# A change to a kernel

A Trainium2 kernel in Tile. Each change is traced through the code before it is run; then its result is given, and at the end why.

## The inputs

From the reference program:

~~~python
D_MODEL = 1024
BATCH = 1
SEQ = 1024
DEPTH = 1
HEAD_DIM = 64
CONV_HEADS = 4
ATTN_HEADS = 8
SGU_HEADS = 4
CONV_W = CONV_HEADS * HEAD_DIM
ATTN_W = ATTN_HEADS * HEAD_DIM
SGU_W = SGU_HEADS * HEAD_DIM
D_MIX = CONV_W + ATTN_W + SGU_W
D_IN_PROJ = 3 * CONV_W + 3 * ATTN_W + 2 * SGU_W
CONV_WIDTH = 3
Q_BLOCK = 128
CHUNK = 128
D_FF = 4 * D_MODEL
PLE_DIM = 256
EPS = 1e-6
kernel_name = "hybrid_conv_stickbreak_sgu_block"
_drawn_inputs = setup_inputs
def setup_inputs(seed: int = 0) -> dict:
    key = jax.random.key(seed)
    ks = jax.random.split(key, 17)
    def nrm(k, shape, scale):
        return jax.random.normal(k, shape, jnp.float32) * scale
    def gain(k, shape):
        return 1.0 + 0.05 * jax.random.normal(k, shape, jnp.float32)
    return {
        "x": nrm(ks[0], (BATCH, SEQ, D_MODEL), 1.0),
        "p": nrm(ks[1], (DEPTH, BATCH, SEQ, PLE_DIM), 1.0),
        "norm1_g": gain(ks[2], (DEPTH, D_MODEL)),
        "w_in": nrm(ks[3], (DEPTH, D_MODEL, D_IN_PROJ), D_MODEL ** -0.5),
        "conv_w": nrm(ks[4], (DEPTH, CONV_WIDTH, CONV_W), CONV_WIDTH ** -0.5),
        "q_norm_g": gain(ks[5], (DEPTH, HEAD_DIM)),
        "k_norm_g": gain(ks[6], (DEPTH, HEAD_DIM)),
        "sgu_norm_g": gain(ks[7], (DEPTH, SGU_W)),
        "sgu_w": nrm(ks[8], (DEPTH, SGU_HEADS, CHUNK, CHUNK), CHUNK ** -0.5),
        "sgu_b": gain(ks[9], (DEPTH, SGU_HEADS, CHUNK)),
        "w_out": nrm(ks[10], (DEPTH, D_MIX, D_MODEL), D_MIX ** -0.5),
        "norm2_g": gain(ks[11], (DEPTH, D_MODEL)),
        "w_ff1": nrm(ks[12], (DEPTH, D_MODEL, D_FF), D_MODEL ** -0.5),
        "w_ff2": nrm(ks[13], (DEPTH, D_FF, D_MODEL), D_FF ** -0.5),
        "norm3_g": gain(ks[14], (DEPTH, D_MODEL)),
        "w_ple_gate": nrm(ks[15], (DEPTH, D_MODEL, D_MODEL), D_MODEL ** -0.5),
        "w_ple_proj": nrm(ks[16], (DEPTH, PLE_DIM, D_MODEL), PLE_DIM ** -0.5),
    }
def setup_inputs(seed=0):
    import zlib
    import numpy as np
    out = dict(_drawn_inputs(seed))
    spreads = {}
    factors = {'q_norm_g': 5.839, 'k_norm_g': 5.822, 'sgu_norm_g': 5.89, 'sgu_b': 4.35, 'norm3_g': 35.417}
    for name, (base, spread) in spreads.items():
        noise = np.random.default_rng([zlib.crc32(name.encode()), seed]).standard_normal(out[name].shape)
        drawn = base * np.exp(spread * noise) if base else spread * noise
        out[name] = __import__('jax').numpy.asarray(drawn.astype(out[name].dtype))
    for name, factor in factors.items():
        out[name] = (out[name] * factor).astype(out[name].dtype)
    return out
~~~

## The kernel

This version passes the check below.

~~~python
from contextlib import ExitStack
import concourse.bass as bass
import concourse.tile as tile
from concourse import mybir
from concourse._compat import with_exitstack
F32 = mybir.dt.float32
F32R = mybir.dt.float32r
AF = mybir.ActivationFunctionType
ALU = mybir.AluOpType
AX = mybir.AxisListType
P = 128
T = 1024
D = 1024
KT = D // P
HT = 512
HD = 64
PLE = 256
NCH = 4
EPS = 1e-6
STAGES = 7
WBUFS = 20
SLOTS = 56
WARM = 8
UNITS = [(0, 3), (3, 3), (6, 2)]
@with_exitstack
def hybrid_block(ctx: ExitStack, tc: tile.TileContext, a: dict):
    nc = tc.nc
    PSUM = bass.MemoryType.PSUM
    const = ctx.enter_context(tc.tile_pool(name="const", bufs=1))
    wp = ctx.enter_context(tc.tile_pool(name="wp", bufs=WBUFS))
    stp = ctx.enter_context(tc.tile_pool(name="stp", bufs=STAGES))
    sp = ctx.enter_context(tc.tile_pool(name="sp", bufs=SLOTS))
    tp = ctx.enter_context(tc.tile_pool(name="tp", bufs=6))
    small = ctx.enter_context(tc.tile_pool(name="small", bufs=4))
    dram = ctx.enter_context(tc.tile_pool(name="dram", bufs=1, space=bass.MemoryType.DRAM))
    ps_mm = ctx.enter_context(tc.tile_pool(name="ps_mm", bufs=2, space=PSUM))
    ps_z = ctx.enter_context(tc.tile_pool(name="ps_z", bufs=2, space=PSUM))
    ps_tr = ctx.enter_context(tc.tile_pool(name="ps_tr", bufs=3, space=PSUM))
    ps_av = ctx.enter_context(tc.tile_pool(name="ps_av", bufs=1, space=PSUM))
    n_of = [0]
    def name(s):
        n_of[0] += 1
        return f"{s}_{n_of[0]}"
    def slot(s, dt=F32, shape=(P, HT)):
        return sp.tile(list(shape), dt, tag="slot", name=name(s))
    def stage(src, cols=HT, queue=nc.sync):
        t = stp.tile([P, HT], F32, tag="stage", name=name("stage"))[:, :cols]
        queue.dma_start(t, src)
        return t
    def pair(s, shape=(P, HT)):
        return slot(s + "_hi", F32R, shape), slot(s + "_lo", F32R, shape)
    def halves(s, dt=F32, shape=(P, HT)):
        return [slot(s, dt, shape) for _ in range(2)]
    def tmp(s, dt=F32, shape=(P, HT)):
        return tp.tile(list(shape), dt, tag="tmp", name=name(s))
    def half_tmp(s, dt=F32):
        return tp.tile([P, 256], dt, tag="half", name=name(s), bufs=3)
    def bank(pool, s):
        return pool.tile([P, HT], F32, tag=pool.name, name=name(s))
    av_bank = bank(ps_av, "av")
    av_of, turn_of = [0], [0]
    def wide_bank(s):
        turn_of[0] ^= 1
        return bank((ps_mm, ps_z)[turn_of[0]], s)
    half = [slice(0, HT), slice(HT, T)]
    def block(t):
        return t // 4, slice(t % 4 * P, (t % 4 + 1) * P)
    ones = const.tile([P, P], F32, name="ones")
    nc.gpsimd.memset(ones, 1.0)
    warm = bank(ps_tr, "warm")
    for _ in range(WARM):
        nc.tensor.matmul(warm[:, :P], ones, ones, start=True, stop=True)
    ident = const.tile([P, P], F32, name="ident")
    nc.gpsimd.memset(ident, 0.0)
    nc.gpsimd.affine_select(out=ident, in_=ident, pattern=[[-1, P]], base=0,
                            channel_multiplier=1, compare_op=ALU.not_equal, fill=1.0)
    mhalf = const.tile([P, 8], F32, name="mhalf")
    nc.gpsimd.memset(mhalf, -0.5)
    def load_const(key, shape):
        t = const.tile(list(shape), F32, name=f"c_{key}")
        nc.gpsimd.dma_start(t, a[key])
        return t
    g1 = load_const("g1", [P, KT])
    g2 = load_const("g2", [P, KT])
    g3 = load_const("g3", [P, KT])
    gq = load_const("gq", [P, 1])
    gk = load_const("gk", [P, 1])
    def split(src, hi, lo, scale=None, low=nc.vector):
        if scale is None:
            nc.scalar.copy(hi, src)
            low.tensor_tensor(out=lo, in0=src, in1=hi, op=ALU.subtract)
        else:
            nc.scalar.activation(hi, src, AF.Copy, scale=scale)
            nc.vector.scalar_tensor_tensor(out=lo, in0=src, scalar=scale, in1=hi,
                                           op0=ALU.mult, op1=ALU.subtract)
    def load_w(src, cols, low=nc.vector):
        st = stage(src, cols)
        hi = wp.tile([P, 384], F32R, tag="w", name=name("whi"))
        lo = wp.tile([P, 384], F32R, tag="w", name=name("wlo"))
        split(st, hi[:, :cols], lo[:, :cols], low=low)
        return hi, lo
    def load_units(src):
        out = []
        for u0, n in UNITS:
            hi, lo = load_w(src[:, u0 * P:(u0 + n) * P], n * P)
            out += [(hi[:, i * P:(i + 1) * P], lo[:, i * P:(i + 1) * P]) for i in range(n)]
        return out
    def product(ps, terms, first=True, last=True):
        for i, ((lh, ll), (rh, rl)) in enumerate(terms):
            nc.tensor.matmul(ps, lh, rh, start=first and i == 0, stop=False)
            nc.tensor.matmul(ps, lh, rl, start=False, stop=False)
            nc.tensor.matmul(ps, ll, rh, start=False, stop=last and i == len(terms) - 1)
    def cols(parts, sl):
        return parts[0][:, sl], parts[1][:, sl]
    def power_mhalf(out, in_, n):
        nc.gpsimd.tensor_tensor(out=out, in0=in_, in1=mhalf[:, :n], op=ALU.pow)
    def square_sum(acc, src, first, eng=nc.gpsimd):
        if first:
            nc.scalar.activation(acc, src, AF.Square)
        else:
            sq = tmp("sq")
            nc.scalar.activation(sq, src, AF.Square)
            eng.tensor_tensor(out=acc, in0=acc, in1=sq, op=ALU.add)
    def mean_square(acc, s):
        ps = bank(ps_tr, "ms_ps")
        for t in range(4):
            nc.tensor.matmul(ps[:, 2 * t:2 * t + 2], acc[:, t * P:(t + 1) * P], ones[:, :2],
                             start=True, stop=True)
        ms = small.tile([P, 4], F32, tag=f"ms{s}", name=name("ms"), bufs=1)
        nc.vector.tensor_scalar(out=ms, in0=ps.rearrange("p (t two) -> p t two", two=2)[:, :4, 0],
                                scalar1=1.0 / D, scalar2=EPS, op0=ALU.mult, op1=ALU.add)
        r = small.tile([P, 4], F32, tag=f"r{s}", name=name("r"), bufs=1)
        power_mhalf(r, ms, 4)
        return ms, r
    def spread(r, R):
        diag = slot("diag", shape=(P, 4, P))
        nc.vector.tensor_tensor(
            out=diag, in0=ident.unsqueeze(1).broadcast_to([P, 4, P]),
            in1=r.unsqueeze(2).broadcast_to([P, 4, P]), op=ALU.mult)
        ps = bank(ps_tr, "R_ps")
        nc.tensor.matmul(ps, ones, diag.rearrange("p t c -> p (t c)"), start=True, stop=True)
        nc.scalar.copy(R, ps)
        return R
    def root_spread(acc, s, R):
        return spread(mean_square(acc, s)[1], R)
    S1 = halves("S1")
    xn = [[None, None] for _ in range(KT)]
    ms1e, r1, r1h = [], [], []
    def normalize(h):
        for k in range(KT):
            xt = stage(a["xT"][k * P:(k + 1) * P, half[h]])
            xn[k][h] = pair("xn")
            split(xt, *xn[k][h], scale=g1[:, k:k + 1])
            square_sum(S1[h], xt, k == 0, nc.vector)
            yield 1
    def root(h):
        ms, r = mean_square(S1[h], f"1{h}")
        r1h.append(r)
        nc.vector.tensor_scalar_mul(ms, ms, EPS)
        for t in range(4):
            ms1e.append(ms[:, t:t + 1])
            r1.append(r[:, t:t + 1])
    attn_scope = ExitStack()
    at = attn_scope.enter_context(tc.tile_pool(name="at", bufs=2))
    lo_p, hi_p = slice(0, HD), slice(HD, P)
    emitted, waiting = [0], []
    def later(units, piece):
        waiting.append((emitted[0] + units, piece))
    def stream(*gens):
        for g in gens:
            for units in g:
                emitted[0] += units
                yield units
                while waiting and waiting[0][0] <= emitted[0]:
                    units = waiting.pop(0)[1]()
                    emitted[0] += units
                    yield units
        while waiting:
            yield waiting.pop(0)[1]()
    def take(gen, units):
        while units > 0:
            got = next(gen, None)
            if got is None:
                return
            units -= got
            yield got
    def weave(first, first_total, second, second_total):
        done = [0, 0]
        while True:
            if done[0] * second_total <= done[1] * first_total:
                got = next(first, None)
                if got is None:
                    return
                done[0] += got
            else:
                done[1] += next(second, 1000)
    heads = {}
    y_dram = dram.tile([6, 2, P, HT], F32, name="y_dram")
    def project(pr):
        wk = [load_w(a["w_qkv"][pr, k], 384, nc.gpsimd if pr and k % 2 == 0 else nc.vector)
              for k in range(KT)]
        QS = [[None, None], [None, None]]
        KH = [[None, None], [None, None]]
        KL = [None, None]
        V = [None] * 4
        low_q = [None, None]
        heads[pr] = QS, KH, KL, V, low_q
        for t in range(KT):
            th, ts = block(t)
            if t % 4 == 0:
                KL[th] = slot("KL", F32R)
                KH[0][th] = slot("KH", F32R)
                QS[0][th] = slot("QS", F32R)
                low_q[th] = slot("q_lo", F32R)
                QS[1][th] = slot("QS", F32R)
                KH[1][th] = slot("KH", F32R)
            ps = bank(ps_mm, "qkv_ps")[:, :384]
            for k0 in range(0, KT, 2):
                product(ps, [(cols(xn[k][th], ts), wk[k]) for k in (k0, k0 + 1)],
                        k0 == 0, k0 == KT - 2)
                yield 18
            sq = half_tmp("qk_sq")
            nc.scalar.activation(sq, ps[:, :256], AF.Square)
            ss = small.tile([P, 4], F32, tag="ss", name=name("ss"))
            nc.vector.tensor_reduce(out=ss, in_=sq.rearrange("p (h d) -> p h d", d=HD),
                                    axis=AX.X, op=ALU.add)
            nc.vector.tensor_scalar(out=ss, in0=ss, scalar1=1.0 / HD, scalar2=ms1e[t],
                                    op0=ALU.mult, op1=ALU.add)
            rs = small.tile([P, 4], F32, tag="rs", name=name("rs"))
            power_mhalf(rs, ss, 4)
            if t % 2 == 0:
                qk = tp.tile([P, 2, 256], F32, tag="qk", name=name("qk"), bufs=2)
            nc.vector.tensor_tensor(
                out=qk[:, t % 2].rearrange("p (h d) -> p h d", d=HD),
                in0=ps[:, :256].rearrange("p (h d) -> p h d", d=HD),
                in1=rs.unsqueeze(2).broadcast_to([P, 4, HD]), op=ALU.mult)
            if t % 2 == 0:
                V[t // 2] = slot("V", F32R, (P, 2, 2, 2, HD))
            v = V[t // 2][:, t % 2]
            split(ps[:, 256:].rearrange("p (h d) -> p h d", d=HD), v[:, :, 0], v[:, :, 1], scale=r1[t])
            if t % 2 == 1:
                later(72, lambda t=t, qk=qk: turn_qk(heads[pr], t, qk))
    def turn_qk(head, t, qk):
        QS, KH, KL, _, low_q = head
        th = t // 4
        tr = bank(ps_tr, "qk_tr")
        for i in range(2):
            for j in range(2):
                o = j * 256 + i * P
                nc.tensor.transpose(tr[:, o:o + P], qk[:, i, j * P:(j + 1) * P], ident)
        ws = slice((t % 4 - 1) * P, (t % 4 + 1) * P)
        split(tr[:, :256], QS[0][th][:, ws], low_q[th][:, ws], scale=gq)
        split(tr[:, 256:], KH[0][th][:, ws], KL[th][:, ws], scale=gk)
        if t % 4 == 3:
            nc.scalar.copy(KH[1][th][hi_p], KH[0][th][hi_p])
            nc.scalar.copy(KH[1][th][lo_p], KH[0][th][hi_p])
            nc.scalar.copy(KH[0][th][hi_p], KH[0][th][lo_p])
            nc.vector.tensor_copy(QS[1][th][hi_p], QS[0][th][hi_p])
            nc.vector.tensor_copy(QS[1][th][lo_p], low_q[th][hi_p])
            nc.vector.tensor_copy(QS[0][th][hi_p], low_q[th][lo_p])
        return 8
    PROJECT = KT * 72 + 32
    def attend(pr):
        QS, KH, KL, V, _ = heads[pr]
        yb = halves("y_b")
        weights = {}
        def stick(hh, g):
            own = slice(hh * HD, (hh + 1) * HD)
            weights[hh, g] = []
            for t in (2 * g, 2 * g + 1):
                W = (t + 1) * P
                th, ts = block(t)
                diag = slice(t * P, W)
                rem = at.tile([P, T], F32, tag="rem", name=name("rem"), bufs=3)
                wt = at.tile([P, T], F32, tag="wt", name=name("wt"), bufs=4)
                for kh in reversed(range(th + 1)):
                    n = min(HT, W - kh * HT)
                    ks = slice(kh * HT, kh * HT + n)
                    z = bank(ps_z, "z")[:, :n]
                    nc.tensor.matmul(z, QS[hh][th][:, ts], KH[hh][kh][:, :n],
                                     start=True, stop=False)
                    nc.tensor.matmul(z, QS[hh][th][own, ts], KL[kh][own, :n],
                                     start=False, stop=True)
                    nc.scalar.activation(rem[:, ks], z, AF.Sigmoid, scale=-HD ** -0.5)
                    nc.scalar.activation(wt[:, ks], z, AF.Sigmoid, scale=HD ** -0.5)
                for buf, fill in ((rem, 1.0), (wt, 0.0)):
                    nc.gpsimd.affine_select(
                        out=buf[:, diag], in_=buf[:, diag], pattern=[[-1, P]], base=0,
                        channel_multiplier=1, compare_op=ALU.is_gt, fill=fill)
                back = rem[:, :W][:, ::-1]
                nc.vector.tensor_tensor_scan(out=back, data0=back, data1=back, initial=1.0,
                                             op0=ALU.mult, op1=ALU.bypass)
                (nc.vector if t in (3, 5, 7) else nc.gpsimd).tensor_tensor(
                    out=wt[:, :W - 1], in0=wt[:, :W - 1], in1=rem[:, 1:W], op=ALU.mult)
                weights[hh, g].append(wt)
                yield 2 * (t + 1) + 10
        def gather(hh, g):
            own = slice(hh * HD, (hh + 1) * HD)
            wts = weights.pop((hh, g))
            av_of[0] ^= 1
            av = av_bank[:, av_of[0] * 256:(av_of[0] + 1) * 256]
            def turn(j):
                tr = bank(ps_tr, "w_tr")
                n = 0
                parts = []
                for kb in (2 * j, 2 * j + 1):
                    first = 0 if kb <= 2 * g else 1
                    parts.append((kb, n, first))
                    for i in range(first, 2):
                        nc.tensor.transpose(tr[:, n:n + P], wts[i][:, kb * P:(kb + 1) * P], ident)
                        n += P
                hi, lo = tmp("wT_hi", F32R), tmp("wT_lo", F32R)
                split(tr[:, :n], hi[:, :n], lo[:, :n])
                return parts, hi, lo, n // P
            turned = []
            for j in range(-2, g + 1):
                if j + 2 <= g:
                    turned.append(turn(j + 2))
                    yield 2 * turned[-1][3] + 10
                if j < 0:
                    continue
                parts, hi, lo, _ = turned.pop(0)
                for kb, o, first in parts:
                    m = 256 - first * P
                    lhs = V[kb // 2][:, kb % 2, hh].rearrange("p two d -> p (two d)")
                    for part in (hi, lo):
                        nc.tensor.matmul(av[:, first * P:], lhs, part[:, o:o + m],
                                         start=kb == 0 and part is hi,
                                         stop=kb == 2 * g + 1 and part is lo)
                yield 8
            low = half_tmp("av_lo")
            nc.scalar.copy(low[:HD], av[HD:])
            nc.vector.tensor_tensor(out=yb[g // 2][own, (g % 2) * 256:(g % 2 + 1) * 256],
                                    in0=av[:HD], in1=low[:HD], op=ALU.add)
            if hh == 1 and g % 2 == 0:
                nc.sync.dma_start(y_dram[pr, g // 2], yb[g // 2])
        steps = [(0, g) for g in range(4)] + [(1, g) for g in reversed(range(4))]
        yield from stick(*steps[0])
        for i, step in enumerate(steps):
            if i + 1 < len(steps):
                yield from stick(*steps[i + 1])
            yield from gather(*step)
    ATTEND = 2 * (72 + 8 * 10 + 72 + 10 * 10 + 80)
    gs_b = const.tile([P, 256], F32, name="gs_b")
    nc.gpsimd.dma_start(gs_b, a["sgu_g"].partition_broadcast(P))
    sgb = load_const("sgu_b", [P, 4])
    cw = load_const("conv_w", [P, 2, 3])
    def gating():
        wsT = slot("wsT", shape=(P, 4, P))
        nc.sync.dma_start(wsT, a["sgu_wT"])
        nc.gpsimd.affine_select(out=wsT, in_=wsT, pattern=[[0, 4], [1, P]], base=0,
                                channel_multiplier=-1, compare_op=ALU.is_ge, fill=0.0)
        ws = pair("ws", (P, 4, P))
        split(wsT, *ws)
        wk = vu_parts
        def mix(th, vp, vu):
            turned = [slot("y_c") for _ in range(2)]
            for j in range(2):
                ps = bank(ps_tr, "sv").rearrange("p (g n) -> p g n", g=2)
                yc = tmp("yc", shape=(P, 4, 2, HD))
                for i in range(2):
                    g = 2 * j + i
                    product(ps[:, i], [((ws[0][:, g], ws[1][:, g]), (vp[0][:, g], vp[1][:, g]))])
                    for c in range(2):
                        nc.vector.scalar_tensor_tensor(
                            out=yc[:, 2 * c:2 * c + 2, i],
                            in0=ps[:, i, c * P:(c + 1) * P].rearrange("p (t e) -> p t e", e=HD),
                            scalar=sgb[:, g:g + 1], in1=vu[c][:, :, 256 + g * HD:256 + (g + 1) * HD],
                            op0=ALU.add, op1=ALU.mult)
                later(30 + 20 * j, lambda j=j, yc=yc: turn_c(th, j, yc, turned[j]))
            return 24
        def turn_c(th, j, yc, y):
            tr = bank(ps_tr, "c_tr")
            for t in range(4):
                nc.tensor.transpose(tr[:, t * P:(t + 1) * P],
                                    yc[:, t].rearrange("p g e -> p (g e)"), ident)
            nc.scalar.copy(y, tr)
            nc.sync.dma_start(y_dram[4 + j, th], y)
            return 8
        for t in range(KT):
            th, ts = block(t)
            ps = wide_bank("vu_ps")
            for k in range(KT):
                product(ps, [(cols(xn[k][th], ts), wk[k])], k == 0, k == KT - 1)
                yield 12
            if t % 4 == 0:
                root(th)
                yield 1
            if t % 4 == 0:
                vp = [at.tile([P, 4, 4 * HD], F32R, tag="rem", name=name("vn"), bufs=3)
                      for _ in range(2)]
                vus = []
            if t % 2 == 0:
                vus.append(at.tile([P, 2, HT], F32, tag="wt", name=name("vu"), bufs=4))
            vu = vus[-1][:, t % 2]
            nc.scalar.activation(vu, ps, AF.Gelu, scale=r1[t])
            v = vu[:, :256]
            v4 = v.rearrange("p (g e) -> p g e", e=HD)
            sq = half_tmp("v_sq")
            nc.scalar.activation(sq, v, AF.Square)
            ss = small.tile([P, 4], F32, tag="vss", name=name("vss"))
            nc.vector.tensor_reduce(out=ss, in_=sq.rearrange("p (g e) -> p g e", e=HD),
                                    axis=AX.X, op=ALU.add)
            nc.vector.tensor_scalar(out=ss, in0=ss, scalar1=1.0 / HD, scalar2=EPS,
                                    op0=ALU.mult, op1=ALU.add)
            rs = small.tile([P, 4], F32, tag="vrs", name=name("vrs"))
            power_mhalf(rs, ss, 4)
            nc.vector.tensor_tensor(out=v4, in0=v4, in1=rs.unsqueeze(2).broadcast_to([P, 4, HD]),
                                    op=ALU.mult)
            nc.vector.tensor_tensor(out=v, in0=v, in1=gs_b, op=ALU.mult)
            here = slice(t % 4 * HD, (t % 4 + 1) * HD)
            split(v4, vp[0][:, :, here], vp[1][:, :, here])
            if t % 4 == 3:
                later(250, lambda th=th, vp=vp, vu=vus: mix(th, vp, vu))
    y_a = []
    def convolve():
        R1 = [spread(r, slot("R1")) for r in r1h]
        yield 32
        for i in range(2):
            u = halves("cv_u")
            acc = halves("cv_acc")
            y_a.append(acc)
            for which in ("c", "h", "b"):
                wu = load_units(a["w_conv"]["chb".index(which) * 2 + i])
                for h in range(2):
                    ps = bank(ps_mm, "cv_ps")
                    for k in range(KT):
                        product(ps, [(wu[k], xn[k][h])], k == 0, k == KT - 1)
                        yield 12
                    if which == "c":
                        nc.vector.tensor_tensor(out=u[h], in0=ps, in1=R1[h], op=ALU.mult)
                    elif which == "h":
                        nc.vector.tensor_tensor(out=u[h], in0=ps, in1=u[h], op=ALU.mult)
                        nc.gpsimd.tensor_tensor(out=u[h], in0=u[h], in1=R1[h], op=ALU.mult)
                        nc.scalar.activation(acc[h], u[h], AF.Copy, scale=cw[:, i, 2:3])
                        for back in (1, 2):
                            w = cw[:, i, 2 - back:3 - back]
                            spans = [(u[h][:, :HT - back], acc[h][:, back:])]
                            if h:
                                spans.append((u[0][:, HT - back:], acc[1][:, :back]))
                            for src, dst in spans:
                                nc.vector.scalar_tensor_tensor(out=dst, in0=src, scalar=w, in1=dst,
                                                               op0=ALU.mult, op1=ALU.add)
                        nc.gpsimd.tensor_tensor(out=acc[h], in0=acc[h], in1=R1[h], op=ALU.mult)
                    else:
                        nc.vector.tensor_tensor(out=acc[h], in0=ps, in1=acc[h], op=ALU.mult)
    CONVOLVE = 6 * 2 * KT * 12
    pp_dram = dram.tile([KT, P, T], F32, name="pp_dram")
    p_parts = [[None, None], [None, None]]
    wple = []
    for h in range(2):
        for k in range(2):
            st = stage(a["pT"][k * P:(k + 1) * P, half[h]])
            if h == 0:
                wple.append([load_w(a["w_ple_proj"][k * P:(k + 1) * P, :384], 384)])
            p_parts[k][h] = pair("p")
            split(st, *p_parts[k][h])
    for c0, n in UNITS[1:]:
        for k in range(2):
            wple[k].append(load_w(a["w_ple_proj"][k * P:(k + 1) * P, c0 * P:(c0 + n) * P], n * P))
    vu_parts = []
    first_half = normalize(0)
    for n in range(KT):
        next(first_half)
        st = stage(a["w_vu"][n])
        vu_parts.append(pair("vu"))
        split(st, *vu_parts[n])
        pp = at.tile([P, T], F32, tag="wt", name=name("pp"), bufs=4)
        for h in range(2):
            ps = wide_bank("pp_ps")
            product(ps, [(cols(wple[k][n // 3], slice(n % 3 * P, (n % 3 + 1) * P)), p_parts[k][h])
                         for k in range(2)])
            (nc.vector.tensor_copy if h else nc.scalar.copy)(pp[:, half[h]], ps)
        nc.gpsimd.dma_start(pp_dram[n], pp)
    for _ in normalize(1):
        pass
    alone = stream(gating(), project(0))
    fill = stream(project(1), project(2), project(3), convolve())
    for _ in alone:
        pass
    for pr in range(4):
        while waiting:
            emitted[0] += waiting.pop(0)[1]()
        weave(attend(pr), ATTEND, fill, PROJECT if pr < 3 else CONVOLVE * 0.72)
    y = [[], []]
    def bring(h):
        i = len(y[h])
        src = stage(y_dram[i, h]) if i < 6 else y_a[i - 6][h]
        y[h].append(pair("y"))
        split(src, *y[h][-1])
    for i in range(7):
        bring(0)
        for _ in take(fill, CONVOLVE * 0.28 / 7):
            pass
    for _ in fill:
        pass
    bring(0)
    attn_scope.close()
    late = ctx.enter_context(tc.tile_pool(name="late", bufs=14))
    def late_slot(s):
        return late.tile([P, HT], F32, tag="late", name=name(s))
    def again(src):
        return stage(src, queue=nc.gpsimd)
    S2 = halves("S2")
    h_res = [[None, None] for _ in range(KT)]
    hn = [[None, None] for _ in range(KT)]
    R2 = [[], []]
    for h in range(2):
        for n in range(KT):
            if h == 1 and n == 2:
                R2[0].append(root_spread(S2[0], "20", late_slot("R2")))
            wu = load_units(a["w_out"][n])
            xt = again(a["xT"][n * P:(n + 1) * P, half[h]])
            ps = wide_bank("o_ps")
            product(ps, [(wu[k], y[h][k]) for k in range(KT)])
            if h == 0:
                bring(1)
            hr = h_res[n][h] = late_slot("h") if n < 6 else slot("h")
            nc.vector.tensor_tensor(out=hr, in0=ps, in1=xt, op=ALU.add)
            hn[n][h] = pair("hn")
            split(hr, *hn[n][h], scale=g2[:, n:n + 1])
            square_sum(S2[h], hr, n == 0)
    h3 = [[None, None] for _ in range(KT)]
    R3 = [[], []]
    n_chunks = 4 * D // P // NCH
    def feed_up(i):
        wu = load_units(a["w_ff1"][i])
        f = []
        for h in range(2):
            ps = wide_bank("f_ps")
            product(ps, [(wu[k], hn[k][h]) for k in range(KT)])
            t1 = tmp("f1")
            if not R2[h]:
                R2[h].append(root_spread(S2[h], f"2{h}", late_slot("R2")))
            nc.vector.scalar_tensor_tensor(out=t1, in0=ps, scalar=0.0, in1=R2[h][0],
                                           op0=ALU.max, op1=ALU.mult)
            t2 = tmp("f2")
            nc.scalar.activation(t2, t1, AF.Square)
            fh = pair("f")
            nc.scalar.activation(fh[0], t1, AF.Square)
            nc.vector.tensor_tensor(out=fh[1], in0=t2, in1=fh[0], op=ALU.subtract)
            f.append(fh)
        return f
    def feed_down(c, f, wu, n, h):
        ps = wide_bank("d_ps")
        product(ps, [(wu[n % 2 * NCH + k], f[k][h]) for k in range(NCH)])
        nc.vector.tensor_tensor(out=h_res[n][h], in0=ps, in1=h_res[n][h], op=ALU.add)
    ahead = []
    for c in range(n_chunks):
        f = ahead + [feed_up(c * NCH + i) for i in range(len(ahead), NCH)]
        if c < n_chunks - 1:
            ahead = [feed_up((c + 1) * NCH)]
            for n2 in range(KT // 2):
                wu = load_units(a["w_ff2"][c, n2])
                for n in (2 * n2, 2 * n2 + 1):
                    for h in range(2):
                        feed_down(c, f, wu, n, h)
        else:
            S3 = halves("S3")
            for h in range(2):
                for n in range(KT):
                    if h == 1 and n == 2:
                        R3[0].append(root_spread(S3[0], "30", slot("R3")))
                    if n % 2 == 0:
                        wu = load_units(a["w_ff2"][c, n // 2])
                    feed_down(c, f, wu, n, h)
                    h3[n][h] = pair("h3")
                    split(h_res[n][h], *h3[n][h], scale=g3[:, n:n + 1])
                    square_sum(S3[h], h_res[n][h], n == 0)
    for n0 in range(0, KT, 2):
        wus = [load_units(a["w_ple_gate"][n]) for n in (n0, n0 + 1)]
        for h in range(2):
            for n in (n0, n0 + 1):
                pp = again(pp_dram[n][:, half[h]])
                last = n == KT - 1 and h == 1
                for c in (slice(0, 256), slice(256, HT)) if last else (slice(0, HT),):
                    ps = wide_bank("g_ps")[:, c]
                    product(ps, [(wus[n - n0][k], cols(h3[k][h], c)) for k in range(KT)])
                    if not R3[h]:
                        R3[h].append(root_spread(S3[h], f"3{h}", slot("R3")))
                    gt = tmp("gt")[:, c]
                    nc.vector.tensor_tensor(out=gt, in0=ps, in1=R3[h][0][:, c], op=ALU.mult)
                    nc.scalar.activation(gt, gt, AF.Sigmoid)
                    nc.vector.tensor_tensor(out=gt, in0=gt, in1=pp[:, c], op=ALU.mult)
                    ot = tmp("ot")[:, c]
                    nc.vector.tensor_tensor(out=ot, in0=gt, in1=h_res[n][h][:, c], op=ALU.add)
                    queue = nc.sync if n0 == KT - 2 else nc.gpsimd
                    queue.dma_start(a["out"][n * P:(n + 1) * P, half[h]][:, c], ot)
def kernel(**inputs):
    import numpy as np
    import concourse.bacc as bacc
    from concourse.bass_utils import run_bass_kernel_spmd
    i = {k: np.asarray(v) for k, v in inputs.items()}
    w_in = i["w_in"][0]
    q0, k0, v0, u0, s0 = 768, 1280, 1792, 2304, 2560
    def per_k(w):
        return w.reshape(-1, P, w.shape[1])
    def blocks(w):
        n = w.shape[1] // P
        return w.reshape(KT, P, n, P).transpose(2, 1, 0, 3).reshape(n, P, KT * P)
    def chunk_blocks(w):
        n_chunks = w.shape[0] // (NCH * P)
        r = w.reshape(n_chunks, NCH, P, KT // 2, 2, P)
        return r.transpose(0, 3, 2, 4, 1, 5).reshape(n_chunks, KT // 2, P, 2 * NCH * P)
    def column(g):
        return g.reshape(-1, P).T
    qkv = [np.concatenate([w_in[:, o + pr * P:o + (pr + 1) * P] for o in (q0, k0, v0)], axis=1)
           for pr in range(4)]
    arrays = {
        "xT": i["x"][0].T,
        "pT": i["p"][0, 0].T,
        "g1": column(i["norm1_g"][0]),
        "g2": column(i["norm2_g"][0]),
        "g3": column(i["norm3_g"][0]),
        "gq": np.concatenate([i["q_norm_g"][0]] * 2)[:, None],
        "gk": np.concatenate([i["k_norm_g"][0]] * 2)[:, None],
        "w_qkv": np.stack([per_k(w) for w in qkv]),
        "w_vu": per_k(np.concatenate([w_in[:, s0:], w_in[:, u0:s0]], axis=1)),
        "w_conv": np.concatenate([blocks(w_in[:, 256:512]), blocks(w_in[:, 512:768]),
                                  blocks(w_in[:, :256])]),
        "conv_w": i["conv_w"][0].reshape(3, 2, P).transpose(2, 1, 0),
        "sgu_g": i["sgu_norm_g"][0],
        "sgu_wT": i["sgu_w"][0].transpose(2, 0, 1),
        "sgu_b": i["sgu_b"][0].T,
        "w_out": blocks(np.concatenate([i["w_out"][0][256:], i["w_out"][0][:256]])),
        "w_ff1": blocks(i["w_ff1"][0]),
        "w_ff2": chunk_blocks(i["w_ff2"][0]),
        "w_ple_gate": blocks(i["w_ple_gate"][0]),
        "w_ple_proj": i["w_ple_proj"][0],
    }
    arrays = {k: np.ascontiguousarray(v) for k, v in arrays.items()}
    nc = bacc.Bacc("TRN2", target_bir_lowering=False, num_devices=1)
    a = {k: nc.dram_tensor(f"in_{k}", v.shape, F32, kind="ExternalInput").ap()
         for k, v in arrays.items()}
    a["out"] = nc.dram_tensor("out_T", (D, T), F32, kind="ExternalOutput").ap()
    with tile.TileContext(nc, schedule_with_timeline_sim=True) as tc:
        hybrid_block(tc, a)
    r = run_bass_kernel_spmd(nc, [{f"in_{k}": v for k, v in arrays.items()}], core_ids=[0])
    return np.ascontiguousarray(r.results[0]["out_T"].T)[None]
~~~

## The check

Each version is built for the chip and then run in the instruction-level simulator with its race detector on. The run must end, and the outputs must be finite and agree with the reference within bounds. A version can fail by a data race, a semaphore race, a deadlock, NaN or inf, wrong values, a read of memory that it has not written, or a refusal by the build. The simulator fills memory that was never written with NaN and refuses most reads of bytes that still belong to an earlier tile. Tile gives a tile its slot at its first write; tiles of one tag take their slots in the order in which the code first writes them, while other ready work may be reordered; a deadlock over slots is found when the kernel is built.

## Change 1, to the kernel above

~~~diff
--- before.py
+++ after.py
@@ -19,7 +19,7 @@
 EPS = 1e-6
 STAGES = 7
 WBUFS = 20
-SLOTS = 56
+SLOTS = 48
 WARM = 8
 UNITS = [(0, 3), (3, 3), (6, 2)]
 @with_exitstack
@@ -194,6 +194,12 @@
                 done[0] += got
             else:
                 done[1] += next(second, 1000)
+    KZ = [[[const.tile([P, HT], F32R, name=f"KZ{par}{hh}{th}") for th in range(2)]
+           for hh in range(2)] for par in range(2)]
+    for par in range(2):
+        for hh in range(2):
+            for th in range(2):
+                nc.gpsimd.memset(KZ[par][hh][th][hi_p if hh == 0 else lo_p].bitcast(F32), 0.0)
     heads = {}
     y_dram = dram.tile([6, 2, P, HT], F32, name="y_dram")
     def project(pr):
@@ -201,14 +207,13 @@
               for k in range(KT)]
         QS = [[None, None], [None, None]]
         KH = [[None, None], [None, None]]
-        KL = [None, None]
+        KL = KZ[pr % 2]
         V = [None] * 4
         low_q = [None, None]
         heads[pr] = QS, KH, KL, V, low_q
         for t in range(KT):
             th, ts = block(t)
             if t % 4 == 0:
-                KL[th] = slot("KL", F32R)
                 KH[0][th] = slot("KH", F32R)
                 QS[0][th] = slot("QS", F32R)
                 low_q[th] = slot("q_lo", F32R)
@@ -250,7 +255,11 @@
                 nc.tensor.transpose(tr[:, o:o + P], qk[:, i, j * P:(j + 1) * P], ident)
         ws = slice((t % 4 - 1) * P, (t % 4 + 1) * P)
         split(tr[:, :256], QS[0][th][:, ws], low_q[th][:, ws], scale=gq)
-        split(tr[:, 256:], KH[0][th][:, ws], KL[th][:, ws], scale=gk)
+        nc.scalar.activation(KH[0][th][:, ws], tr[:, 256:], AF.Copy, scale=gk)
+        for hh, own in enumerate((lo_p, hi_p)):
+            nc.vector.scalar_tensor_tensor(out=KL[hh][th][own, ws], in0=tr[own, 256:],
+                                           scalar=gk[own], in1=KH[0][th][own, ws],
+                                           op0=ALU.mult, op1=ALU.subtract)
         if t % 4 == 3:
             nc.scalar.copy(KH[1][th][hi_p], KH[0][th][hi_p])
             nc.scalar.copy(KH[1][th][lo_p], KH[0][th][hi_p])
@@ -265,7 +274,6 @@
         yb = halves("y_b")
         weights = {}
         def stick(hh, g):
-            own = slice(hh * HD, (hh + 1) * HD)
             weights[hh, g] = []
             for t in (2 * g, 2 * g + 1):
                 W = (t + 1) * P
@@ -279,7 +287,7 @@
                     z = bank(ps_z, "z")[:, :n]
                     nc.tensor.matmul(z, QS[hh][th][:, ts], KH[hh][kh][:, :n],
                                      start=True, stop=False)
-                    nc.tensor.matmul(z, QS[hh][th][own, ts], KL[kh][own, :n],
+                    nc.tensor.matmul(z, QS[hh][th][:, ts], KL[hh][kh][:, :n],
                                      start=False, stop=True)
                     nc.scalar.activation(rem[:, ks], z, AF.Sigmoid, scale=-HD ** -0.5)
                     nc.scalar.activation(wt[:, ks], z, AF.Sigmoid, scale=HD ** -0.5)
~~~

### Trace

1. The diff, hunk by hunk.
- `SLOTS = 48`: pool `sp`, tag "slot", loses 8 buffers of 2048 bytes per partition.
- `KZ`: 8 tiles of [128, 512] F32R in `const`. The half opposite each head's own half is zeroed through a float32 bitcast.
- `KL = KZ[pr % 2]`: the two "KL" slots per head pair disappear.
- `turn_qk`: the K split becomes one ScalarE activation and two VectorE operations, on partitions 0-63 and 64-127.
- `stick`: `own` goes, and the second matmul contracts over 128 partitions against `KL[hh][kh]`.

2. Space. The pool frees 8 x 2048 = 16384 bytes. KZ takes 8 x 2048 = 16384. The sum is unchanged, so no new space refusal arises.

3. Do the new operands obey the engine rules? `KL[hh][th][own, ws]`, `tr[own, 256:]`, `gk[own]` and `KH[0][th][own, ws]` all start at partition 0 or at 64. Only `tr` is a PSUM tensor; the scalar and the other input are in SBUF and start in the same quadrant. The memset is on GpSimd into SBUF. F32R has four bytes, so the bitcast keeps the shape. Nothing here is illegal by the printed rules.

4. Does the wider product keep the value? For hh = 0, `QS[0]` holds q_hi in the low half and q_lo in the high half. `KZ[..][0]` holds k_lo low and zeros high, so the product is q_hi*k_lo. For hh = 1, `QS[1][th][hi_p]` is q_hi, `[lo_p]` is q_lo, and `KZ[..][1]` is zero in `lo_p`. The result is again q_hi*k_lo. The added terms are finite values times zero.

5. Who writes the KZ bytes before a read? The memset covers the other half over all 512 columns. Turns at t = 1, 3 write columns 0-255 and 256-511 of th = 0, and t = 5, 7 those of th = 1. The read `[:, :n]` is covered. Parity 0 is rewritten by pair 2 after pair 0 has been read; both use the same tile, so Tile orders write after read.

6. The slots now have to be counted. In the opening, S1 2, xn 32 and vu_parts 16 come to 50, above 48. Is that a cycle? p_parts are free after the pp products. The last xn pair waits for `S1[0]` and `S1[1]`, which `root(0)` and `root(1)` read with no slot of their own. `wsT` and `ws` wait for vu_parts, released by the t = 7 products. Those need banks, and `vu` tiles of tag "wt": 4 tiles for 8 blocks. The second `vp` of th = 1 ("rem", bufs=3) waits for `mix`, but no vu product waits for it. Other ready work may pass, so this resolves with a delay.

7. `attend(0)` with `project(1)`. At the start xn 32 plus KH 4, QS 4, V 4 gives 44. `yb[1]` is first written at attend unit 302. By then stick(0,3) has been issued at unit 226, so the hh = 0 QS and KH (4 slots) can go, and project(1) has written V, QS, q_lo, KH, V. That is 44 - 4 + 1 + 5 + 1 = 47. Later, turn 5 (project unit 520, attend unit about 692) reaches 49. Its last tile waits for V2 and `yb[1]` from gather(1,2), whose remaining matmuls and "half" tile depend on none of the blocked work. No cycle here.

8. Convolve tail and `bring(0)`. Before the seventh bring, acc 4 and y 12 stand beside xn. The last product over `xn[k][0]` is at convolve unit 1088, and that bring comes near 1172, so 16 xn slots are already releasable. This closes.

9. The w_out loop. At h = 0, n = 6: y0 16, y1 14, hn 14, h 1, S2 1, acc 1 = 47. At h = 1, n = 6: hn 16 + 14, y1 16, h 3, S2 1 = 50. The n = 7 product needs no slot and releases y1, so the wait ends.

10. Feed-forward. What holds slots on entry? `hn` has 8 x 2 pairs = 32. `hr = ... late_slot("h") if n < 6 else slot("h")` puts n = 6, 7 of both halves into slots: 4. S2 is gone after `root_spread`. That is 36 long-lived tiles. hn is read by every `feed_up`, through the last one, for `i` = 31. h_res is read to the end of the kernel. Free: 48 - 36 = 12.

11. Run chunk 0. `f = ahead + [feed_up(c * NCH + i) ...]` makes four feed_ups, each with `fh = pair("f")` for two halves, so 4 slots each. feed_up(0): 40 used. feed_up(1): 44. feed_up(2): 48. feed_up(3) needs a 49th slot for `fh[0]`, written by `nc.scalar.activation(fh[0], t1, AF.Square)`.

12. Can anything release a slot first? The f tiles are released by `feed_down`, whose product runs `for k in range(NCH)` and so reads `f[3][h]` in every accumulation group. `f[0][0]` goes only after all eight n groups have read it. Four wide banks (ps_mm 2, ps_z 2) can be opened at most, and none can be evacuated without f[3]. hn cannot go, because feed_up(4) and later read it, and their f tiles stand behind f[3] in the tag's order. h_res has later readers and is updated in place. So f[3] waits for feed_down, and feed_down waits for f[3].

13. Check against 56: 36 + 16 for f + 4 for `ahead` = 56, exactly the old SLOTS. The "KL" tiles were dead by this phase, so dropping them saves nothing here. Even without `ahead` the need is 52, above 48.

14. Weighing. The KZ arithmetic, coverage and space hold. The smaller pool cannot carry the feed-forward phase on any schedule: 52 tiles must be live together. The forecast is a slot deadlock, found while the kernel is built and before any value is computed. The remaining doubt is a builder check on the bitcast memset of an F32R tile, about which the Trainium skill does not say.

Verdict before the run: it deadlocks (chance of passing: 3 in 100).

### Result

The version deadlocked.

~~~text
DeadlockException: Deadlock detected!
Tile f_hi_1471_6399 (needed by I-6401, InstActivation from kernel.py::548) is waiting for a slot of tag 'slot' of pool 'sp' (bufs=48); all of that tag's slots are held by f_hi_1408_6132, f_hi_1419_6180, f_hi_1433_6231, f_hi_1438_6264, f_hi_1452_6315, f_hi_1457_6348, f_lo_1409_6133, f_lo_1420_6181, f_lo_1434_6232, f_lo_1439_6265, f_lo_1453_6316, f_lo_1458_6349, h_1250_5573, h_1267_5631, h_1377_6022, h_1392_6076, hn_hi_1145_5219, hn_hi_1162_5277, hn_hi_1180_5337, hn_hi_1198_5397, hn_hi_1216_5457, hn_hi_1234_5517, hn_hi_1251_5575, hn_hi_1268_5633, hn_hi_1283_5687, hn_hi_1297_5739, hn_hi_1318_5808 [cut]
Tile f1_1493_6512 (needed by I-6513, InstTensorScalarPtr from kernel.py::543) is waiting for a slot of tag 'tmp' of pool 'tp' (bufs=6); all of that tag's slots are held by f1_1469_6395, f1_1474_6428, f1_1488_6479, f2_1470_6397, f2_1475_6430, f2_1489_6481.
Tile whi_1543_6756 (needed by I-6758, InstTensorCopy from kernel.py::90) is waiting for a slot of tag 'w' of pool 'wp' (bufs=20); all of that tag's slots are held by whi_1501_6528, whi_1504_6534, whi_1511_6596, whi_1514_6602, whi_1517_6608, whi_1524_6670, whi_1527_6676, whi_1530_6682, whi_1537_6744, whi_1540_6750, wlo_1502_6529, wlo_1505_6535, wlo_1512_6597, wlo_1515_6603, wlo_1518_6609, wlo_1525_6671, wlo_1528_6677, wlo_1531_6683, wlo_1538_6745, wlo_1541_6751.
Tile stage_1587_6984 (needed by I-6985, InstDMACopy from kernel.py::48) is waiting for a slot of tag 'stage' of pool 'stp' (bufs=7); all of that tag's slots are held by stage_1542_6754, stage_1549_6816, stage_1552_6822, stage_1555_6828, stage_1568_6900, stage_1571_6906, stage_1574_6912.
Tile d_ps_1509_6580 (needed by I-6581, InstMatmult from kernel.py::110) is waiting for a slot of tag 'ps_mm' of pool 'ps_mm' (bufs=2); all of that tag's slots are held by d_ps_1507_6552, f_ps_1492_6487.
[cut]
~~~

## Trying a fix

Steps 11 and 12 found this. The held list prints 12 `f` tiles and four `h` tiles; the rest, partly cut, is likely the 32 `hn`, filling bufs=48. `f_hi_1471_6399` is `feed_up(3)`'s. For all 56 of step 13 to fit, eight tiles must leave `sp`; scoping `KZ` to attention frees eight slots' bytes for `late`.

~~~diff
--- before.py
+++ after.py
@@ -195,5 +195,5 @@
             else:
                 done[1] += next(second, 1000)
-    KZ = [[[const.tile([P, HT], F32R, name=f"KZ{par}{hh}{th}") for th in range(2)]
+    KZ = [[[at.tile([P, HT], F32R, tag=f"KZ{par}{hh}{th}", name=f"KZ{par}{hh}{th}", bufs=1) for th in range(2)]
            for hh in range(2)] for par in range(2)]
     for par in range(2):
@@ -505,7 +505,7 @@
     bring(0)
     attn_scope.close()
-    late = ctx.enter_context(tc.tile_pool(name="late", bufs=14))
-    def late_slot(s):
-        return late.tile([P, HT], F32, tag="late", name=name(s))
+    late = ctx.enter_context(tc.tile_pool(name="late", bufs=22))
+    def late_slot(s, dt=F32):
+        return late.tile([P, HT], dt, tag="late", name=name(s))
     def again(src):
         return stage(src, queue=nc.gpsimd)
@@ -524,7 +524,10 @@
             if h == 0:
                 bring(1)
-            hr = h_res[n][h] = late_slot("h") if n < 6 else slot("h")
+            hr = h_res[n][h] = late_slot("h")
             nc.vector.tensor_tensor(out=hr, in0=ps, in1=xt, op=ALU.add)
-            hn[n][h] = pair("hn")
+            if h == 0 and n < 2:
+                hn[n][h] = late_slot("hn_hi", F32R), late_slot("hn_lo", F32R)
+            else:
+                hn[n][h] = pair("hn")
             split(hr, *hn[n][h], scale=g2[:, n:n + 1])
             square_sum(S2[h], hr, n == 0)
~~~

`late` holds 16 `h`, 4 `hn` and 2 `R2`: 22 tiles, 45056 bytes, equal to `at` with `KZ` (28672 + 16384). In `sp`, 28 `hn`, 16 `f` and 4 `ahead` make exactly 48, the same zero margin as 56 before. The w_out loop peaks near 45, and the last chunk stays below 48 once `hn` goes. Remaining risks are a changed schedule in attention and a later build check on the bitcast memset, neither reached by the first run. Chance of passing: 84 in 100.

The patched version passed the check.

The build now completes and the values agree with the reference, so the patch cures the fault; it was not run on a chip. All of change 1 stays: `SLOTS = 48`, `KZ`, and the wider product. `KZ` moves from `const` to `at` and now shares bytes with `late`, so `late` tiles placed there wait for attention's last reads. The feed-forward still fills `sp` exactly. That the cut holders are `hn` rests on the code's count, as the cause's "likely" says. No hunk was tested alone.

## Why change 1 failed

The check's slot rule decides the case: tiles of one tag get their slots at their first writes, in the order of the code. Tiles that must be live together have to fit in `bufs`: here no reordering can let the release of the `f` tiles come first, since the `feed_down` that releases them reads `f[3]`. `SLOTS = 56` protected the same feed-forward lines before the change, with no slot to spare once `ahead` is counted.

On a chip. The build stops while the instructions are being ordered, so no program exists and nothing reaches a chip.

The trace in hindsight. The forecast was right, and by the real cause; steps 10 to 12 decided it. The build got as far as the feed-forward, so the slot questions of steps 6 to 9 did not stop it. The doubt in step 14 is settled: the patched version keeps the bitcast memset on the `KZ` tiles and passes. It also confirms the values that step 4 derived for the wider product, which the failing version never reached.

To carry over. When a change shrinks a shared pool because some tiles have left it, count the live tiles of that tag in every phase of the kernel, since the peak may lie where the removed tiles were already dead. Here the peak was the feed-forward's 52 to 56 slots, which the removed `KL` tiles never touched.
